# A change to a kernel

A Trainium2 kernel in raw Bass. Each change is traced through the code before it is run; then its result is given, and at the end why.

## The inputs

From the reference program:

~~~python
D_MODEL = 1024
BATCH = 1
SEQ = 512
DEPTH = 1
N_MEM = 256
CONV_CH = D_MODEL
CONV_WIDTH = 31
N_HEADS = 8
HEAD_DIM = D_MODEL // N_HEADS
ATTN_W = N_HEADS * HEAD_DIM
IDX_HEADS = 8
IDX_DIM = 64
TOPK_MAX = 256
Q_BLOCK = 128
X_HEADS = 4
X_HEAD_DIM = 128
X_W = X_HEADS * X_HEAD_DIM
D_FF = 4 * D_MODEL
EPS = 1e-6
IN_SIZES = (CONV_CH, CONV_CH, ATTN_W, ATTN_W, ATTN_W, IDX_HEADS * IDX_DIM, IDX_DIM, IDX_HEADS, D_MODEL, D_MODEL)
IN_WIDTH = sum(IN_SIZES)
ML_HEADS = 4
ML_QK = 64
ML_V = 128
ML_CONV = 4
ML_CHUNK = 64
MLA_HEADS = 8
MLA_NOPE = 64
MLA_ROPE = 32
MLA_V = 64
MLA_Q_RANK = 256
MLA_KV_RANK = 128
ROPE_THETA = 10000.0
D_FF_2 = 4 * D_MODEL
ML_WIDTH = ML_HEADS * ML_V
MLA_WIDTH = MLA_HEADS * MLA_V
MIX_WIDTH = ML_WIDTH + MLA_WIDTH
QK_COLS = 2 * ML_HEADS * ML_QK
GATE_COLS = 2 * ML_HEADS
IN_WIDTH_2 = QK_COLS + 2 * ML_WIDTH + GATE_COLS + MLA_Q_RANK + MLA_KV_RANK + MLA_ROPE
_drawn_inputs = setup_inputs
def setup_inputs(seed=0):
    out = dict(first_inputs(seed))
    for name, value in second_inputs(seed + 1).items():
        if name != "x":
            out[name + "_2"] = value
    return out
def setup_inputs(seed=0):
    import zlib
    import numpy as np
    out = dict(_drawn_inputs(seed))
    spreads = {}
    factors = {'norm_mix_g': 3.359,
     'b_gate': 8.0,
     'conv_ln_g': 5.128,
     'conv_ln_b': 5.342,
     'norm_x_g': 8.0,
     'norm_mem_g': 8.0,
     'conv_b_2': 15.195,
     'q_norm_2': 7.379,
     'kv_norm_2': 2.695,
     'norm_ffn_g': 4.187,
     'ml_head_norm_2': 7.511}
    for name, (base, spread) in spreads.items():
        noise = np.random.default_rng([zlib.crc32(name.encode()), seed]).standard_normal(out[name].shape)
        drawn = base * np.exp(spread * noise) if base else spread * noise
        out[name] = jnp.asarray(drawn.astype(out[name].dtype))
    for name, factor in factors.items():
        out[name] = (out[name] * factor).astype(out[name].dtype)
    return out
~~~

## The kernel

This version passes the check below. Parts that the changes do not touch are left out, as marked.

~~~python
from contextlib import ExitStack
import numpy as np
import concourse.bass as bass
from concourse import mybir
ALU = mybir.AluOpType
ACT = mybir.ActivationFunctionType
AX = mybir.AxisListType
F32 = mybir.dt.float32
F32R = mybir.dt.float32r
I32 = mybir.dt.int32
P = 128
D = 1024
# ... lines 13 to 20 left out
HEADS = 8
# ... lines 22 to 24 left out
XH = 4
ML_HEADS = 4
ML_QK = 64
ML_V = 128
ML_TAPS = 4
MLA_HEADS = 8
# ... lines 31 to 41 left out
STAGES = [("V", 8), ("KI", 1), ("QI", 4), ("MK", 4), ("MV", 4), ("C", 16), ("G", 13), ("ATT", 16),
          ("GL", 3), ("AO", 8), ("CO", 8), ("MX", 8), ("QX", 4), ("OX", 4), ("FF1", 64), ("CQ", 2), ("CKV", 1),
          ("KR", 1), ("QK", 4), ("UQ", 2), ("UKV", 1), ("OA", 1), ("VM", 4), ("OM", 3), ("WO", 8), ("FF2", 64)]
CH = {}
_n = 0
for _name, _count in STAGES:
    CH[_name] = _n
    _n += _count
CHUNKS = _n
OUTS = [("V", 8), ("KI", 1), ("QI", 4), ("MK", 4), ("MV", 2), ("C", 16), ("G", 13), ("ATT", 16),
        ("GL", 3), ("AO", 8), ("CO", 8), ("MX", 8), ("QX", 4), ("OX", 8), ("FF1", 64), ("CQ", 2), ("CKV", 1),
        ("KR", 1), ("QK", 4), ("UQ", 8), ("UKV", 8), ("OA", 1), ("VM", 4), ("OM", 3), ("WO", 11), ("FF2", 68)]
O = {}
_n = 0
for _name, _count in OUTS:
    O[_name] = _n
    _n += _count
DVE_FROM = O["AO"]
# ... lines 60 to 81 left out
CONSTS = [("ident", P), ("ones", P), ("bias", T), ("maskT", P), ("misc", 8)]
# ... lines 83 to 88 left out
EPS_COL, INV_COL, SIGN_COL, ONE_COL = 0, 1, 2, 3
# ... lines 90 to 97 left out
gains_ready gate_step gated gates_done gates_late gates_turned gcols_done hg_hi hg_ready ki_split kr_moved
kv_keys_done kv_odd kv_values_done late_landed ln_added ln_hi ln_inv ln_root ln_scaled ln_silu ln_squared ln_sum
logits_ready mean2 mem_added mem_scaled mem_squared mix_added mix_hi mix_ready ml_conv ml_decay ml_den ml_diag
ml_floor ml_gated ml_hi ml_inv ml_mrow ml_ones ml_out ml_ready ml_root ml_s ml_sT ml_saved ml_scaled ml_sq
ml_turned ml_var norm2 o_gated o_hi o_ready o_scaled o_turned ox_first pT_copied pT_ready p_inv p_ready p_scaled
pad_zeroed post_added post_first post_scaled post_summed pv_done q_moved q_roped q_zeroed qi_split qk_pad
qk_rows_zeroed qk_silu relu_ready res_sq res_sqg rope_done rope_q rope_step row_step rows_done rstd_ready
rt_cols rt_done rt_turned s_masked s_ready scales_ready score_added sines spread_done squares
squares_added ssq_added ssqg_added start_hi start_ready start_scaled stat_ready stat_root tap_done topk_done
topk_step uq_out vm_rows wi_copied wi_turned x2_done x2_gained y_pool y_scaled y_written half_done half_rooted half_sums part_sq part_ssq qk_tanh post_tree post_sq
# ... lines 108 to 115 stand in the diff
TWICE_AT = {5: 0, 16: 1}
Q_ZERO_AT = {3: 0, 12: 1}
KEYS_AT = {0: (1,), 4: (2, 3), 8: (4, 5), 10: (6, 7)}
GATES_AT = 1
EARLY_GATES = 13
# ... lines 121 to 128 left out
def program(nc, stream, xT, memT, cols_in, consts_in, pos_in, out):
    with ExitStack() as ctx:
# ... lines 131 to 169 left out
        table_first = at("table_first", [P, 1], small0 + 416)
        rowinv = at("rowinv", [P, 4], small0 + 320)
        g2g = at("g2g", [P, KB], small0 + 352)
        half_gain = at("half_gain", [P, ML_HEADS], small0 + 384)
        rtcol = at("rtcol", [P, TB], small0 + 448)
        gcols = at("gcols", [P, 2, TB, ML_HEADS], small0 + 2528)
        fcols = at("fcols", [P, TB, ML_HEADS], small0 + 2656)
# ... lines 177 to 208 left out
        ogate = at("ogate", [P, ML_HEADS, T], C0 + 16384)
# ... lines 210 to 212 left out
        v_ml = at("v_ml", [P, TB, ML_HEADS, ML_V + 1], G0 + 16448)
        v_mla = [at(f"v_mla{i}", [P, TB // 2, MLA_HEADS * MLA_V], o) for i, o in enumerate((B0 + 22528, G0 + 24704))]
        qh = at("qh", [P, MLA_HEADS, T], BIAS0)
        kh = at("kh", [P, MLA_HEADS, T], C0)
        gt = at("gt", [P, 6, T], B0)
# ... lines 218 to 231 left out
        mix_hi = [a_hi[:, k, :] for k in range(KB)]
        mix_lo = [a_lo[:, k, :] for k in range(KB)]
        for k, hi, lo in ((4, B0 + 28672, B0 + 30720), (0, B0 + 2048, B0 + 4096), (5, C0 + 26624, C0 + 28672),
                          (6, C0 + 30720, B0 + 10240), (1, G0 + 28800, B0 + 26624), (2, B0 + 6144, B0 + 8192),
                          (3, BIAS0, BIAS0 + 2048), (7, BIAS0 + 4096, BIAS0 + 6144)):
            mix_hi[k] = at(f"mix_hi{k}", [P, T], hi, F32R)[:, :]
            mix_lo[k] = at(f"mix_lo{k}", [P, T], lo, F32R)[:, :]
        o_rows = [at(f"o_rows{p}", [P, TB, P], o) for p, o in enumerate((C0 + 26624, C0, C0 + 4096, C0 + 8192))]
# ... lines 240 to 242 left out
        m_rows = nc.dram_tensor("m_rows", [ML_HEADS, T], F32, kind="Internal").ap()
# ... lines 244 to 247 left out
        ident = con("ident", P)
        ones = con("ones", P)
        eps = con("misc", 1, EPS_COL)
        ps = [ctx.enter_context(nc.psum_tensor(f"bank{i}", [P, 512], F32)) for i in range(8)]
# ... lines 252 to 257 left out
        evac_dve = sem("evac_dve")
# ... lines 259 to 264 left out
        sems = {n: sem(n) for n in SEMAPHORES.split()}
# ... lines 266 to 268 left out
        DSA_G, X_G, MLA_G = 0, HEADS, HEADS + XH
        def keys_of(G, qb):
            return M if X_G <= G < MLA_G else (qb + 1) * P
        def scale_of(G):
            if G < MLA_G:
                return float(P) ** -0.5
            return float(NOPE + ROPE) ** -0.5
        def bias_of(G, qb):
            n = keys_of(G, qb)
            if G < X_G and qb > 0:
                return bias[:, qb, 0:n]
            if G < X_G or G >= MLA_G:
                return con("bias", n, T - n)
            return con("bias", n, 0)
        def out_of(G):
# ... lines 284 to 289 stand in the diff
            return ps[qb // 2][:, 256 * (qb % 2):256 * (qb % 2) + n]
        def ml_norms(b):
            return ps[b][:, :].rearrange("p (t c) -> p t c", t=2)[:, :, ML_V]
        def up_bank(s, g, o0, j):
            if s == 1 and g == 0 and j in (4, 5):
                return j + 2
            return (o0 + j) % RING
        def wo_bank(j):
            return ps[(BESIDE_BANK, 6)[j] if j < 2 else (O["WO"] + j) % RING]
# ... lines 299 to 323 left out
        def _(pool):
            nc.gpsimd.memset(conv_in[:, :, 0:PAD], 0.0).then_inc(sems["pad_zeroed"], 1)
            def remainder(c, j):
                pool.wait_ge(w_hi_done, c + 1)
                nc.gpsimd.tensor_tensor(w_lo[:, j, :], w_raw[:, j, :], w_hi[:, j, :].bitcast(F32),
                                        ALU.subtract).then_inc(w_lo_done, 1)
            last = CH["FF2"] // RING
            mix = CH["WO"] // RING
# ... lines 332 to 335 left out
            pool.wait_ge(sems["pv_done"], 4 * MLA_G)
# ... lines 337 to 345 left out
            for c in range(CH["OA"], CH["OM"]):
                remainder(c, c % RING)
            def second_residual(unit, steps):
                pool.wait_ge(sems["rstd_ready"], 8)
                pool.wait_ge(sems["s_ready"], 4 * MLA_G + unit + 1)
# ... lines 351 to 359 left out
            def ml_lo(h):
                pool.wait_ge(sems["ml_hi"], h + 1)
                if h == 1:
                    pool.wait_ge(sems["rope_done"], MLA_HEADS)
                nc.gpsimd.tensor_tensor(mix_lo[h], hml[:, h % 2, :], mix_hi[h].bitcast(F32), ALU.subtract
# ... lines 365 to 367 left out
            for c in range(CH["OM"], CH["WO"] + 1):
# ... lines 369 to 372 left out
            remainder(CH["WO"] + 1, 1)
# ... lines 374 to 376 left out
            remainder(CH["WO"] + 2, 2)
            ml_lo(2)
            remainder(CH["WO"] + 3, 3)
# ... lines 380 to 383 left out
            def post_add(h, j):
# ... lines 385 to 387 left out
                nc.gpsimd.tensor_tensor(res[:, j, t], res[:, j, t], mixed[:, j, t], ALU.add
# ... lines 389 to 399 left out
            for h in range(2):
                t = slice(h * HT, h * HT + HT)
                for j in POOL_ADDS:
                    pool.wait_ge(sems["y_scaled"], h * KB + j + 1)
                    nc.gpsimd.tensor_tensor(y_out[:, j, t], ffy[:, j, t], res[:, j, t], ALU.add
                                            ).then_inc(sems["y_pool"], 1)
        @block.tensor
        def _(pe):
# ... lines 408 to 413 left out
            def bank_free(o, first=None):
                if (o if first is None else first) >= DVE_FROM + RING:
                    pe.wait_ge(evac_dve, o - RING + 1 - DVE_FROM)
                elif first is not None or RING <= o <= DVE_FROM:
# ... lines 418 to 486 left out
            def attend(G0, n_heads, score, value, hook=None):
# ... lines 488 to 502 left out
                def values_out(n):
                    U, G, qb = 4 * G0 + n, G0 + n // 4, n % 4
                    pe.wait_ge(sems["pT_copied"], U + 1)
                    if qb == 0 and G > 0:
                        pe.wait_ge(sems["o_ready"], G)
# ... lines 508 to 549 left out
            token_major(CH["V"], O["V"], TB, xu_hi, xu_lo, sems["start_ready"], 0, x_scales(0, (3, 2)), first=1)
# ... lines 551 to 633 left out
            pe.wait_ge(evac_act, DVE_FROM)
            ln_total(1)
            for j in range(KB):
                c, o = CH["AO"] + j, O["AO"] + j
                chunk(c, c % RING, o, o % RING, c_hi, c_lo, ready=sems["o_ready"] if j == 0 else None)
# ... lines 639 to 642 left out
            def xq_chunk(h, ks=range(KB)):
                if ks[0] == 0:
                    last = O["QX"] + (h - RING if h < XH - 1 else 0)
                    pe.wait_ge(evac_dve, last + 1 - DVE_FROM)
# ... lines 647 to 655 left out
            def x_score(G, qb, o):
                h = G - X_G
                pe.wait_ge(evac_dve, O["QX"] + h + 1 - DVE_FROM)
# ... lines 659 to 662 left out
            for j in range(XH):
                c = CH["OX"] + j
                pe.wait_ge(w_lo_done, c + 1)
                for r in range(2):
                    o = O["OX"] + 2 * j + r
                    bank_free(o)
                    for k in range(XH):
                        if j == 0 and r == 0:
                            pe.wait_ge(sems["o_ready"], X_G + k + 1)
# ... lines 672 to 711 left out
            for tb in range(TB):
                m = nc.tensor.transpose(ps[6][:, tb * P:(tb + 1) * P], ssq[:, tb * P:(tb + 1) * P], ident)
# ... lines 714 to 754 left out
            def turn_gates():
                pe.wait_ge(evac_dve, O["VM"] - DVE_FROM)
                pe.wait_ge(sems["gates_done"], 1)
                for tb in range(TB):
                    for i, row in enumerate((0, 3)):
                        c = (i * TB + tb) * ML_HEADS
                        m = nc.tensor.transpose(ps[3][:, c:c + ML_HEADS], gt[0:ML_HEADS, row, tb * P:(tb + 1) * P],
                                                ident[0:ML_HEADS, 0:ML_HEADS])
                m.then_inc(sems["gates_turned"], 1)
            def values_step(tb, k):
                c, o = CH["VM"] + k // 2, O["VM"] + tb
                if tb == 0 and k % 2 == 0:
                    pe.wait_ge(w_lo_done, c + 1)
                if k == 0:
                    pe.wait_ge(evac_dve, o - DVE_FROM)
                bank = ps[BESIDE_BANK][:, :]
# ... lines 771 to 775 left out
                if tb == TB - 1 and k % 2 == 1:
                    m.then_inc(chunk_done, 1)
                elif k == KB - 1:
                    m.then_inc(sems["vm_rows"], 1)
            def gate_step(j, k):
# ... lines 781 to 786 stand in the diff
                    if u < TB * KB:
                        values_step(u // KB, u % KB)
                    else:
                        gate_step(u // KB - TB, u % KB)
            shared = ps[3]
            def ml_step(h, st):
# ... lines 793 to 802 left out
                if 4 <= st < 4 + TB:
# ... lines 804 to 806 left out
                    if h == 0:
                        pe.wait_ge(evac_dve, O["VM"] + jb + 1 - DVE_FROM)
                        pe.wait_ge(sems["ml_ones"], 1)
# ... lines 810 to 812 left out
                    for qb in range(jb, TB):
                        m = mm(ml_block(qb, ML_V + 1), part[:, (qb - jb) * P:(qb - jb + 1) * P], v_ml[:, jb, h, :],
                               jb == 0 and qb % 2 == 0, jb == qb and qb % 2 == 1)
                    m.then_inc(sems["ml_out"], 1)
            def ml_turn(h, st):
                if st == 10:
                    pe.wait_ge(sems["ml_scaled"], h + 1)
                    for qb in range(TB):
                        m = nc.tensor.transpose(ps[0][:, qb * P:(qb + 1) * P], ml_rows[:, qb, :], ident)
                    m.then_inc(sems["ml_turned"], 1)
            def ml_hook(n):
# ... lines 824 to 826 left out
                for h in range(ML_HEADS):
                    ml_step(h, n - ML_START - ML_EVERY * h)
            def ml_turns(n):
                for h in range(ML_HEADS):
                    ml_turn(h, n - ML_START - ML_EVERY * h)
            def mla_score(G, qb, o):
                h = G - MLA_G
# ... lines 834 to 837 left out
            U0 = 4 * MLA_G
            def latent_scores(n):
                pe.wait_ge(sems["p_ready"], U0 + n - 1)
                mla_score(MLA_G + n // 4, n % 4, ps[4 + n % 2][:, 0:(n % 4 + 1) * P]).then_inc(sems["s_ready"], 1)
            def latent_turn(n):
                pe.wait_ge(sems["p_ready"], U0 + n + 1)
                pe.wait_ge(sems["pT_copied"], U0 + n)
                for kb in range(n % 4 + 1):
                    r = slice(kb * P, (kb + 1) * P)
                    m = nc.tensor.transpose(ps[6][:, r], probs[:, n % 2, r], ident)
                m.then_inc(sems["pT_ready"], 1)
# ... lines 849 to 866 stand in the diff
            pe.wait_ge(evac_dve, O["OA"] - DVE_FROM)
            pe.wait_ge(sems["rstd_ready"], 8)
            pe.wait_ge(sems["qk_rows_zeroed"], 2)
            latent_scores(0)
            latent_scores(1)
            chunk(c, c % RING, o, o % RING, a_hi, a_lo, ks=range(4, KB))
# ... lines 873 to 886 stand in the diff
            pair_turn(MLA_HEADS // 2 - 1)
            order = (4, 5, 6, 0, 1, 2, 7, 3)
            def wo_step(j, i):
                c, o, k = CH["WO"] + j, O["WO"] + j, order[i]
                if i == 0:
                    pe.wait_ge(w_lo_done, c + 1)
                    if j == 0:
                        pe.wait_ge(evac_dve, O["WO"] - DVE_FROM)
                    elif j == 1:
                        pe.wait_ge(sems["pT_copied"], 4 * (MLA_G + MLA_HEADS))
                    else:
                        bank_free(o)
                if j == 0 and k < ML_HEADS:
                    pe.wait_ge(sems["ml_ready"], k + 1)
                elif j == 0:
                    pe.wait_ge(sems["o_ready"], MLA_G + k - ML_HEADS + 1)
                m = three(wo_bank(j)[:, :], w_slot(w_hi, c % RING, k), w_slot(w_lo, c % RING, k),
                          mix_hi[k], mix_lo[k], i == 0, i == KB - 1)
                if i == KB - 1:
                    m.then_inc(chunk_done, 1)
            for n in range(4 * MLA_HEADS, ML_END):
                ml_hook(n)
                ml_turns(n)
                for u in range(3 * (n - 4 * MLA_HEADS), 3 * (n - 4 * MLA_HEADS) + 3):
# ... lines 911 to 915 left out
            def wo_part(n, ks=range(KB)):
                j, a, b = WO_PARTS[n]
                c, o = CH["WO"] + j, O["WO"] + WO_WHOLE + n
# ... lines 919 to 922 left out
                for k in ks:
                    m = three(ps[o % RING][:, a:b], w_slot(w_hi, c % RING, k), w_slot(w_lo, c % RING, k),
                              mix_hi[k][:, a:b], mix_lo[k][:, a:b], k == 0, k == KB - 1)
# ... lines 926 to 1022 left out
        def _(act):
            A = nc.scalar
            rounded = [0]
            def round_chunk(c, slot, turn):
# ... lines 1027 to 1029 left out
                A.copy(w_hi[:, slot, :], w_raw[:, slot, :]).then_inc(w_hi_done, 1)
# ... lines 1031 to 1035 left out
            def root(n, dst, bank, scale, width=T, sums=None):
# ... lines 1037 to 1040 left out
                A.activation(dst, ps[bank][:, 0:width], ACT.Sqrt, bias=eps, scale=scale).then_inc(sems["stat_root"], 1)
            def empty(c, o, dst, rows=slice(0, P), width=T, row_block=None):
# ... lines 1043 to 1046 left out
                A.copy(dst, ps[o % RING][rows, 0:width]).then_inc(evac_act, 1)
            def attend(G0, n_heads, hook=None, after=None):
# ... lines 1049 to 1057 left out
                def turned(n):
# ... lines 1059 to 1063 left out
                    A.copy(probsT[:, U % 2, r], turned_bank(U)[:, r]).then_inc(sems["pT_copied"], 1)
                def out_hi(G):
                    o, hi, _ = out_of(G)
                    act.wait_ge(sems["pv_done"], 4 * (G + 1))
                    A.copy(hi, o).then_inc(sems["o_hi"], 1)
# ... lines 1069 to 1109 left out
            for k in range(KB):
                act.wait_ge(sems["start_scaled"], k + 1)
                A.copy(a_hi[:, k, :], x_raw[:, k, :]).then_inc(sems["start_hi"], 1)
# ... lines 1113 to 1130 left out
            for j in range(4):
# ... lines 1132 to 1135 left out
                A.copy(qi_parts[high, 2 * j + 1, :], bank[high, :]).then_inc(evac_act, 1)
# ... lines 1137 to 1153 left out
            for j in range(16):
# ... lines 1155 to 1159 left out
                else:
                    A.copy(conv_in[:, j // 2, PAD:PAD + T], ps[o % RING][:, :]).then_inc(evac_act, 1)
# ... lines 1162 to 1167 left out
            def empty_qk(n):
# ... lines 1169 to 1177 left out
                A.copy(dst, ps[n % 2][:, :]).then_inc(evac_act, 1)
# ... lines 1179 to 1189 left out
            act.wait_ge(evac_act, DVE_FROM)
# ... lines 1191 to 1199 left out
            A.activation(ln_rstd[:, :], ps[STAT][:, :], ACT.Sqrt, bias=eps, scale=1.0 / D).then_inc(sems["ln_root"], 1)
            round_to(CH["AO"] + 3)
            def round_conv(k):
                act.wait_ge(sems["ln_silu"], k + 1)
                A.copy(b_hi[:, k, :], conv_io[:, k, :]).then_inc(sems["ln_hi"], 1)
# ... lines 1205 to 1216 left out
            for j in range(KB):
                round_to(CH["CO"] + j)
                act.wait_ge(sems["mix_added"], j + 1)
                A.copy(a_hi[:, j, :], gate_c[:, j, :]).then_inc(sems["mix_hi"], 1)
# ... lines 1221 to 1232 left out
            for j in range(KB):
                round_to(CH["MX"] + j)
                residual(0, 0, j, col("norm_x_g", j), b_hi, (evac_dve, O["MX"] + j + 1 - DVE_FROM))
# ... lines 1236 to 1242 left out
            for j in range(KB):
                round_to(CH["OX"] + j // 2)
                residual(1, 1, j, col("norm_ffn_g", j), a_hi, (evac_dve, O["OX"] + j + 1 - DVE_FROM))
            round_to(CH["FF1"])
            root(3, rstd[:, :], STAT, 1.0 / D)
            def ff_group(name, s, g, last=None, beside=None, upto=2 * KB):
                c0, o0 = CH[name], O[name]
                for j in range(upto):
# ... lines 1251 to 1258 left out
                    if j < KB:
                        f = g * KB + (32 * s + j)
                        act.wait_ge(evac_dve, g * 16 + (o0 + j + 1 - DVE_FROM))
# ... lines 1262 to 1266 left out
                        A.copy(b_hi[:, j, :], ff_f[:, j % 2, :]).then_inc(sems["f_hi"], 1)
# ... lines 1268 to 1275 left out
            act.wait_ge(sems["pv_done"], 4 * MLA_G)
# ... lines 1277 to 1284 left out
            feed_forward("FF1", 0, lambda i, o: residual(
                2, 2, i, g2g[:, i:i + 1], a_hi, (evac_dve, o + 1 - DVE_FROM), gain_g=col("norm_final_g", i)),
# ... lines 1287 to 1291 left out
            A.activation(sq[:, 0, :], sq[:, 0, :], ACT.Sqrt, bias=eps).then_inc(sems["stat_root"], 1)
            round_to(CH["CKV"])
            for i in range(3):
                act.wait_ge(evac_dve, O["CQ"] + i + 1 - DVE_FROM)
                A.activation(cq_sq[:, i, :], cq[:, i, :], ACT.Square).then_inc(sems["cq_squared"], 1)
                round_to(CH["CQ"] + 1 + i)
            act.wait_ge(evac_dve, O["KR"] + 1 - DVE_FROM)
            A.copy(rot[NOPE:NOPE + ROPE, 1, :], krT[96:128, :]).then_inc(sems["kr_moved"], 1)
# ... lines 1300 to 1302 left out
            g4 = slice(0, ML_HEADS)
            A.activation(gt[g4, 0, :], krT[g4, :], ACT.Identity, bias=col("b_gates_2", 0, p1=ML_HEADS)
                         ).then_inc(sems["gate_step"], 1)
            A.copy(gt[g4, 1, :], krT[32:32 + ML_HEADS, :]).then_inc(sems["gate_step"], 1)
            act.wait_ge(sems["gate_step"], 2)
            A.activation(gt[g4, 2, :], gt[g4, 1, :], ACT.Abs, bias=col("b_gates_2", 1, p1=ML_HEADS)
                         ).then_inc(sems["gate_step"], 1)
            act.wait_ge(sems["gate_step"], 3)
            A.activation(gt[g4, 2, :], gt[g4, 2, :], ACT.Exp, scale=-1.0).then_inc(sems["gate_step"], 1)
            act.wait_ge(sems["gate_step"], 4)
            A.activation(gt[g4, 2, :], gt[g4, 2, :], ACT.Ln, bias=con("misc", 1, ONE_COL, p1=ML_HEADS)
                         ).then_inc(sems["gate_step"], 1)
            round_to(CH["QK"] + 1)
            for i in range(3):
                act.wait_ge(sems["cn_scaled"], i + 1)
                A.copy(cn_hi[:, i, :], cq[:, i, :]).then_inc(sems["cn_hi_done"], 1)
            round_to(CH["QK"] + 2)
            round_to(CH["QK"] + 3)
            def open_gate(j):
                act.wait_ge(evac_dve, (O["OA"] if j == 0 else O["OM"] + j - 1) + 1 - DVE_FROM)
# ... lines 1323 to 1327 left out
            for t in range(2):
# ... lines 1329 to 1331 left out
                A.copy(qh[0:NOPE, 4 * t + 1, :], ps[(o + 2) % RING][NOPE:2 * NOPE, :]).then_inc(sems["q_moved"], 1)
                act.wait_ge(chunk_done, c + 1)
                A.copy(qh[0:NOPE, 4 * t + 3, :], ps[(o + 3) % RING][NOPE:2 * NOPE, :]).then_inc(sems["q_moved"], 1)
                act.wait_ge(sems["rope_q"], t + 1)
                if t == 1:
                    for j in range(4):
                        act.wait_ge(sems["kv_keys_done"], j + 1)
                        A.copy(kh[0:NOPE, 2 * j + 1, :], ps[(O["UKV"] + j) % RING][NOPE:2 * NOPE, :]
                               ).then_inc(sems["kv_odd"], 1)
# ... lines 1341 to 1346 stand in the diff
                    if h == 0:
                        act.wait_ge(sems["ml_saved"], 16)
                    else:
                        act.wait_ge(sems["ml_diag"], TB * h)
                        act.wait_ge(sems["ml_decay"], TB * h)
                    act.dma_start(mrow[:, :], m_rows[h:h + 1, :].to_broadcast([P, T])).then_inc(sems["ml_mrow"], 16)
                if 2 <= st < 2 + TB:
# ... lines 1354 to 1359 left out
                    m = A.activation(decay[:, u % 2, 0:P], negm_diag[:, jb, :], ACT.Exp, bias=g)
                    if jb < TB - 1:
                        m = A.activation(decay[:, u % 2, P:T - jb * P], mrow[:, (jb + 1) * P:T], ACT.Exp,
                                         bias=g, scale=-1.0)
                    m.then_inc(sems["ml_decay"], 1)
                if st == 7:
                    act.wait_ge(sems["ml_out"], 4 * (h + 1))
                    for qb in range(TB):
                        m = A.activation(ml_square[:, qb * P:(qb + 1) * P], ml_block(qb, ML_V), ACT.Square,
                                         accum_out=mcol[:, 2, qb:qb + 1])
                    m.then_inc(sems["ml_sq"], 1)
                if st == 8:
                    act.wait_ge(sems["ml_var"], h + 1)
                    A.activation(mcol[:, 3, :], mcol[:, 2, :], ACT.Sqrt).then_inc(sems["ml_root"], 1)
# ... lines 1374 to 1380 stand in the diff
                    act.dma_start(m_rows[:, :], gt[0:ML_HEADS, 4, :]).then_inc(sems["ml_saved"], 16)
                if n == GATES_AT + 1:
                    act.wait_ge(sems["gcols_done"], 1)
                    A.activation(fcols[:, :, :], gcols[:, 1, :, :], ACT.Exp, scale=-1.0).then_inc(sems["floors_done"], 1)
                if n in cast_at:
                    round_to(cast_at[n])
                for h in range(ML_HEADS):
# ... lines 1388 to 1400 left out
                if BESIDE_DONE.get(n - 1, 0) >= TB:
                    open_gate(BESIDE_DONE[n - 1] - TB + 1)
            U0 = 4 * MLA_G
            def latent_exps(n):
# ... lines 1405 to 1408 left out
                A.activation(probs[:, n % 2, r], ps[4 + n % 2][:, r], ACT.Exp, bias=negmax[:, n % 2:n % 2 + 1],
                             scale=-1.0, accum_out=rowsum[:, n % 2:n % 2 + 1]).then_inc(sems["p_ready"], 1)
            def latent_turned(n):
                act.wait_ge(sems["pT_ready"], U0 + n + 1)
                act.wait_ge(sems["pv_done"], U0 + n - 1)
                r = slice(0, (n % 4 + 1) * P)
# ... lines 1415 to 1431 stand in the diff
                ml_hook(n)
            for j in range(WO_WHOLE):
                round_to(CH["WO"] + j)
                residual(3, None, j, None, None, (evac_dve, O["WO"] + j + 1 - DVE_FROM), src=mixed)
            def wo_square(n):
                j, a, b = WO_PARTS[n]
                act.wait_ge(evac_dve, O["WO"] + WO_WHOLE + n + 1 - DVE_FROM)
# ... lines 1439 to 1443 left out
            def half_root(h, n, bank):
                c = slice(2 * h, 2 * h + 2)
                act.wait_ge(sems["half_sums"], n)
                A.activation(ncol[:, c], ps[bank][:, c], ACT.Sqrt, bias=eps, scale=1.0 / D
# ... lines 1448 to 1488 left out
            def end_square(n):
                j, a, b = PARTS[n]
                act.wait_ge(evac_dve, O["FF2"] + 56 + n + 1 - DVE_FROM)
# ... lines 1492 to 1503 left out
        def _(dve):
# ... lines 1505 to 1511 left out
            def spread_columns(c, dst, done):
                for tb in range(TB):
                    m = V.tensor_scalar(dst[:, tb, :], ident, c[:, tb:tb + 1], None, ALU.mult)
# ... lines 1515 to 1519 left out
            def out_lo(G):
                o, hi, lo = out_of(G)
                dve.wait_ge(sems["o_hi"], G + 1)
                V.tensor_tensor(lo, o, hi.bitcast(F32), ALU.subtract).then_inc(sems["o_ready"], 1)
            def attend(G0, n_heads, hook=None):
                n_units = 4 * n_heads
                def mask(n):
# ... lines 1527 to 1533 left out
                    V.tensor_tensor_reduce(o, o, bias_of(G, qb), -scale_of(G), -TAKEN,
                                           ALU.add, ALU.min, negmax[:, b:b + 1]).then_inc(sems["s_masked"], 1)
# ... lines 1536 to 1554 left out
            def split_x(k):
                dve.wait_ge(sems["start_hi"], KB + k + 1)
                V.tensor_tensor(a_lo[:, k, :], x_raw[:, k, :], a_hi[:, k, :].bitcast(F32), ALU.subtract
                                ).then_inc(sems["start_ready"], 1)
            def add_start(k):
# ... lines 1560 to 1562 left out
                V.tensor_tensor(x_sq[:, 0, :], x_sq[:, 0, :], x_sq[:, k, :], ALU.add).then_inc(sems["squares_added"], 1)
# ... lines 1564 to 1566 left out
            V.tensor_scalar(half_gain[:, :], col("ml_head_norm_2", 0, ML_HEADS), 0.5, None, ALU.mult
                            ).then_inc(sems["gains_ready"], 1)
            for k in range(KB):
                dve.wait_ge(sems["start_hi"], k + 1)
                V.scalar_tensor_tensor(out=xu_lo[:, k, :], in0=x_raw[:, k, :], scalar=col("norm_mix_g", k),
                                       in1=xu_hi[:, k, :].bitcast(F32), op0=ALU.mult, op1=ALU.subtract
# ... lines 1573 to 1620 left out
            for n in range(3 * IDX_HEADS):
# ... lines 1622 to 1624 left out
                if h == 0:
                    keys = (qb + 1) * P
                    V.scalar_tensor_tensor(out=s, in0=r, scalar=w, in1=con("bias", keys, T - keys), op0=ALU.mult,
                                           op1=ALU.add).then_inc(sems["score_added"], 1)
# ... lines 1629 to 1652 left out
            with dve.Fori(0, pairs) as r:
# ... lines 1654 to 1659 left out
                for k in range(TAPS):
                    for e in range(2):
# ... lines 1662 to 1664 left out
                        if k == 0:
                            dve.wait_ge(sems["gated"], 2 * r + (e + 1))
                            V.tensor_scalar(acc, u, w, cols[:, bass.ds(2 * r + (COL["conv_b"] + e), 1)],
                                            ALU.mult, ALU.add).then_inc(sems["tap_done"], 1)
# ... lines 1669 to 1743 left out
            for k in range(KB + 2):
                if k < KB:
                    V.scalar_tensor_tensor(out=conv_io[:, k, :], in0=ps[STAT][:, :], scalar=-1.0 / D,
                                           in1=conv_io[:, k, :], op0=ALU.mult, op1=ALU.add).then_inc(sems["centred"], 1)
# ... lines 1748 to 1771 left out
            for j in range(KB):
# ... lines 1773 to 1775 left out
                dve.wait_ge(evac_dve, O["CO"] + j + 1 - DVE_FROM)
                V.tensor_tensor(gate_c[:, j, :], gate_c[:, j, :], gate_a[:, j, :], ALU.add).then_inc(sems["mix_added"], 1)
                dve.wait_ge(sems["mix_hi"], j + 1)
                V.tensor_tensor(a_lo[:, j, :], gate_c[:, j, :], a_hi[:, j, :].bitcast(F32), ALU.subtract
                                ).then_inc(sems["mix_ready"], 1)
            def add_square(e, i):
# ... lines 1782 to 1787 left out
                else:
                    dve.wait_ge(sems["ssq_added"], n)
                    V.tensor_tensor(ssq[:, :], ssq[:, :], sq[:, i % 2, :], ALU.add).then_inc(sems["ssq_added"], 1)
# ... lines 1791 to 1795 left out
            def accumulate(o, t, i, own=True):
                if own:
                    dve.wait_ge(evac_dve, o - DVE_FROM)
                V.tensor_tensor(t[:, i, :], ps_of(o), t[:, i, :], ALU.add).then_inc(evac_dve, 1)
# ... lines 1800 to 1823 left out
            def ff_group(name, s, g, dst, last=None, beside=None, upto=2 * KB):
                c0, o0 = CH[name], O[name]
                for j in range(upto):
# ... lines 1827 to 1841 left out
                    else:
# ... lines 1843 to 1845 left out
                        else:
                            dve.wait_ge(evac_dve, g * 16 + (o0 + j - DVE_FROM))
                            V.tensor_tensor(dst[:, i, :], bank, dst[:, i, :], ALU.add).then_inc(evac_dve, 1)
# ... lines 1849 to 1855 left out
            def last_ff1(i):
# ... lines 1857 to 1861 left out
                else:
                    dve.wait_ge(sems["ssqg_added"], i)
                    V.tensor_tensor(ssq_g[:, :], ssq_g[:, :], sq_g[:, :], ALU.add).then_inc(sems["ssqg_added"], 1)
# ... lines 1865 to 1918 left out
            def qk_tap(pair, k):
                for e, j in enumerate((pair, pair + 2)):
                    if k == 0:
                        dve.wait_ge(evac_dve, O["QK"] + j + 1 - DVE_FROM)
# ... lines 1923 to 1926 left out
                    else:
                        dve.wait_ge(sems["ml_conv"], 2 * ML_TAPS * pair + 2 * (k - 1) + e + 1)
                        V.scalar_tensor_tensor(out=qk_ml[:, j, :], in0=x, scalar=w, in1=qk_ml[:, j, :],
                                               op0=ALU.mult, op1=ALU.add).then_inc(sems["ml_conv"], 1)
# ... lines 1931 to 1942 left out
            g4 = slice(0, ML_HEADS)
# ... lines 1944 to 1959 left out
            chained(V.tensor_tensor_scan(gt[g4, 3, :], gt[g4, 1, :], gt[g4, 5, :], 0.0, ALU.add, ALU.add))
            qk_out(2)
            qk_out(3)
            for t in range(2):
# ... lines 1964 to 1969 left out
                dve.wait_ge(evac_dve, o + 2 - DVE_FROM)
                V.tensor_tensor(qrot[:, t, :], rot[:, 0, :], rot[:, 1, :], ALU.add).then_inc(sems["rope_q"], 1)
# ... lines 1972 to 1986 left out
            def beside_out(i):
                bank = ps[BESIDE_BANK][:, :]
                if i < TB:
                    if i < TB - 1:
                        dve.wait_ge(sems["vm_rows"], i + 1)
                    else:
                        dve.wait_ge(chunk_done, CH["VM"] + TB)
                    dve.wait_ge(sems["rt_cols"], 1)
                    V.tensor_scalar(v_ml[:, i, :, 0:ML_V], bank.rearrange("p (h v) -> p h v", h=ML_HEADS),
                                    rtcol[:, i:i + 1], None, ALU.mult).then_inc(evac_dve, 1)
                else:
                    dve.wait_ge(chunk_done, CH["OM"] + i - TB + 1)
                    gate_out(i - TB + 1, bank)
            def ml_score_step(h, st):
# ... lines 2001 to 2011 left out
                if st == 8:
# ... lines 2013 to 2024 left out
                    V.scalar_tensor_tensor(out=mcol[:, 2, :], in0=mcol[:, 2, :], scalar=1.0 / ML_V,
                                           in1=mcol[:, 1, :], op0=ALU.mult, op1=ALU.add).then_inc(sems["ml_var"], 1)
            def ml_step(h, st):
                hm = hml[:, h % 2, :]
                if st == 1:
# ... lines 2030 to 2032 left out
                    for b in range(TB):
                        V.scalar_tensor_tensor(out=negm_diag[:, b, :], in0=mrow[:, b * P:(b + 1) * P], scalar=-1.0,
                                               in1=con("maskT", P), op0=ALU.mult, op1=ALU.add
                                               ).then_inc(sems["ml_diag"], 1)
                if st == 9:
# ... lines 2038 to 2040 left out
                    for qb in range(TB):
                        m = V.tensor_scalar(ml_rows[:, qb, :], ml_block(qb, ML_V), mcol[:, 3, qb:qb + 1], None, ALU.mult)
# ... lines 2043 to 2049 left out
            def twice_silu(pair, out, x, t, n):
                dve.wait_ge(sems["qk_tanh"], 3 * pair + n + 1)
                V.scalar_tensor_tensor(out=out, in0=t, scalar=1.0, in1=x, op0=ALU.add, op1=ALU.mult
                                       ).then_inc(sems["qk_silu"], 1)
            def ml_first(n):
                if n == GATES_AT:
                    dve.wait_ge(sems["gates_turned"], 1)
                    V.tensor_copy(gcols[:, :, :, :],
                                  ps[3][:, 0:2 * TB * ML_HEADS].rearrange("p (i t h) -> p i t h", i=2, t=TB)
# ... lines 2059 to 2067 left out
                if n in BESIDE_DONE:
                    beside_out(BESIDE_DONE[n])
                for h in range(ML_HEADS):
                    ml_score_step(h, n - ML_START - ML_EVERY * h)
            def ml_rest(n):
                for h in range(ML_HEADS):
# ... lines 2074 to 2085 left out
            U0 = 4 * MLA_G
            def latent_mask(n):
# ... lines 2088 to 2090 left out
                V.tensor_tensor_reduce(o, o, bias_of(MLA_G + n // 4, n % 4), -scale_of(MLA_G), -TAKEN,
                                       ALU.add, ALU.min, negmax[:, n % 2:n % 2 + 1]).then_inc(sems["s_masked"], 1)
# ... lines 2093 to 2096 left out
            def latent_scaled(n):
                dve.wait_ge(sems["p_inv"], U0 + n + 1)
                dve.wait_ge(sems["pv_done"], U0 + n + 1)
                e = MLA_V * (n // 4 % 2)
                V.tensor_scalar(o_rows[n // 8][:, n % 4, e:e + MLA_V], ps[2][:, 0:MLA_V],
# ... lines 2102 to 2129 stand in the diff
            for n in range(4 * MLA_HEADS, ML_END):
                ml_first(n)
                ml_rest(n)
            for j in range(WO_WHOLE):
                dve.wait_ge(chunk_done, CH["WO"] + j + 1)
                V.tensor_copy(mixed[:, j, :], wo_bank(j)[:, :]).then_inc(evac_dve, 1)
                add_square(3, j)
            def wo_out(n):
# ... lines 2138 to 2140 left out
                else:
                    dve.wait_ge(chunk_done, CH["WO"] + j + 1)
                V.tensor_copy(mixed[:, j, a:b], ps[(O["WO"] + WO_WHOLE + n) % RING][:, a:b]).then_inc(evac_dve, 1)
            def wo_add(n):
# ... lines 2145 to 2150 left out
                V.tensor_tensor(ssq[:, a:b], ssq[:, a:b], sq[:, (WO_WHOLE + n) % 2, a:b], ALU.add
                                ).then_inc(sems["part_ssq"], 1)
            def half_spread(h, n):
# ... lines 2154 to 2157 left out
                for tb in range(2 * h, 2 * h + 2):
                    m = V.tensor_scalar(spread[:, tb, :], ident, ncol[:, tb:tb + 1], None, ALU.mult)
                m.then_inc(sems["spread_done"], 1)
            def post_scale(h, j):
# ... lines 2162 to 2166 left out
                if j == 0:
                    dve.wait_ge(sems["x2_done"], KB)
                    dve.wait_ge(sems["post_scaled"], KB * h + 1)
                    V.tensor_tensor(res[:, 0, t], res[:, 0, t], mixed[:, 0, t], ALU.add).then_inc(sems["post_first"], 1)
            def post_split(h, j):
                t = slice(h * HT, h * HT + HT)
                dve.wait_ge(sems["hg_hi"], KB * (3 + h) + j + 1)
                V.scalar_tensor_tensor(out=a_lo[:, j, t], in0=res[:, j, t], scalar=col("norm_pre_mlp_2", j),
                                       in1=a_hi[:, j, t].bitcast(F32), op0=ALU.mult, op1=ALU.subtract
                                       ).then_inc(sems["hg_ready"], 1)
            def weights_lo(c):
# ... lines 2178 to 2180 left out
                V.tensor_tensor(w_lo[:, j, :], w_raw[:, j, :], w_hi[:, j, :].bitcast(F32), ALU.subtract
                                ).then_inc(w_lo_done, 1)
            def post_tree(h):
                t = slice(h * HT, h * HT + HT)
                dve.wait_ge(sems["post_sq"], KB * (h + 1))
                for n, half in enumerate((4, 2, 1)):
                    V.tensor_tensor(mixed[:, 0:half, t], mixed[:, 0:half, t], mixed[:, half:2 * half, t], ALU.add
# ... lines 2188 to 2230 left out
            def add_part(n):
# ... lines 2232 to 2237 left out
                else:
                    dve.wait_ge(sems["part_ssq"], WO_ADDED + added(n - 1))
                    V.tensor_tensor(ssq[:, a:b], ssq[:, a:b], sq[:, n % 2, a:b], ALU.add
                                    ).then_inc(sems["part_ssq"], 1)
            def end_out(n):
# ... lines 2243 to 2248 left out
                dve.wait_ge(evac_dve, o - DVE_FROM)
                V.tensor_tensor(ffy[:, j, a:b], ps[o % RING][:, a:b], ffy[:, j, a:b], ALU.add).then_inc(evac_dve, 1)
# ... lines 2251 to 2257 left out
            def add_last(h, k):
                t = slice(h * HT, h * HT + HT)
                if k not in POOL_ADDS:
                    dve.wait_ge(sems["y_scaled"], h * KB + k + 1)
                    V.tensor_tensor(y_out[:, k, t], ffy[:, k, t], res[:, k, t], ALU.add).then_inc(sems["y_written"], 1)
# ... lines 2263 to 2417 left out
~~~

## The check

Each version is built for the chip and then run in the instruction-level simulator with its race detector on. The run must end, and the outputs must be finite and agree with the reference within bounds. A version can fail by a data race, a semaphore race, a deadlock, NaN or inf, wrong values, a read of memory that it has not written, or a refusal by the build. The simulator fills memory that was never written with NaN and refuses most reads of bytes that still belong to an earlier tile.

## Change 1, to the kernel above

~~~diff
--- before.py
+++ after.py
@@ -108,8 +108,9 @@
 """
 ML_EVERY, ML_START = 7, 3
 ML_END = ML_EVERY * (ML_HEADS - 1) + ML_START + 13
-BESIDE = [3, 3, 2, 4, 4, 4, 4, 3, 3, 2, 0, 2, 2, 2, 1, 1, 2, 1, 2, 1, 1, 1, 2, 1, 2, 1, 1, 1]
-BESIDE_DONE = {2: 0, 4: 1, 6: 2, 9: 3, 15: 4, 21: 5, 27: 6}
+BESIDE = [3, 3, 2, 4, 4, 4, 4, 3, 3, 2, 0, 1, 2, 2, 1, 1, 1, 0, 1, 1, 2, 1, 1, 1, 1, 0, 1, 2, 2, 2, 1]
+PAIR_TURN_AT = {10: 0, 17: 1, 25: 2}
+BESIDE_DONE = {2: 0, 4: 1, 6: 2, 9: 3, 16: 4, 24: 5, 30: 6}
 BESIDE_BANK = 7
 CONV_AT = {0: 0, 4: 1}
 SILU_AT = {4: (0, 2), 14: (1, 3)}
@@ -284,6 +285,8 @@
             if G < X_G:
                 return ps[2][:, :], c_hi[:, G, :], c_lo[:, G, :]
             return ps[2][:, :], xo_hi[:, G - X_G, :], xo_lo[:, G - X_G, :]
+        def pair_bank(p):
+            return ps[BESIDE_BANK if p < MLA_HEADS // 2 - 1 else 2]
         def turned_bank(U):
             return ps[6 + U % 2]
         def ml_block(qb, n):
@@ -781,6 +784,7 @@
                 c, o = CH["OM"] + j, O["OM"] + j
                 if k == 0:
                     pe.wait_ge(evac_dve, o - DVE_FROM)
+                    pe.wait_ge(sems["o_ready"], MLA_G + j)
                 chunk(c, c % RING, None, BESIDE_BANK, a_hi, a_lo, ks=range(k, k + 1))
             def beside(n):
                 for u in range(sum(BESIDE[:n]), sum(BESIDE[:n + 1])):
@@ -849,18 +853,17 @@
             def latent_values(n):
                 h, nk = n // 4, n % 4 + 1
                 pe.wait_ge(sems["pT_copied"], U0 + n + 1)
-                if n % 8 == 0:
-                    pe.wait_ge(sems["o_ready"], MLA_G + n // 8)
-                else:
-                    pe.wait_ge(sems["o_scaled"], n)
+                pe.wait_ge(sems["o_scaled"], n)
                 for kb in range(nk):
                     m = mm(ps[2][:, 0:MLA_V], probsT[:, n % 2, kb * P:(kb + 1) * P],
                            v_mla[kb // 2][:, kb % 2, h * MLA_V:(h + 1) * MLA_V], kb == 0, kb == nk - 1)
                 m.then_inc(sems["pv_done"], 1)
             def pair_turn(p):
                 pe.wait_ge(sems["o_scaled"], 8 * p + 8)
+                if p < MLA_HEADS // 2 - 1:
+                    pe.wait_ge(evac_dve, O["OM"] + p - DVE_FROM)
                 for qb in range(TB):
-                    m = nc.tensor.transpose(ps[2][:, qb * P:(qb + 1) * P], o_rows[p][:, qb, :], ident)
+                    m = nc.tensor.transpose(pair_bank(p)[:, qb * P:(qb + 1) * P], o_rows[p][:, qb, :], ident)
                 m.then_inc(sems["o_turned"], 1)
             c, o = CH["OA"], O["OA"]
             chunk(c, c % RING, o, o % RING, a_hi, a_lo, ks=range(4))
@@ -873,14 +876,11 @@
             for n in range(4 * MLA_HEADS):
                 if n + 2 < 4 * MLA_HEADS:
                     latent_scores(n + 2)
-                turning = n >= 8 and n % 8 == 1
-                if n >= 8 and n % 8 == 2:
-                    latent_values(n - 2)
+                if n in PAIR_TURN_AT:
+                    pair_turn(PAIR_TURN_AT[n])
                 ml_hook(n)
-                if turning:
-                    pair_turn(n // 8 - 1)
                 latent_turn(n)
-                if n >= 1 and not turning:
+                if n >= 1:
                     latent_values(n - 1)
                 ml_turns(n)
             latent_values(4 * MLA_HEADS - 1)
@@ -1341,6 +1341,7 @@
                 for i in range(4):
                     A.copy(qh[rr, 4 * t + i, :], qrot[ROPE * i:ROPE * (i + 1), t, :]).then_inc(sems["q_roped"], 1)
             round_to(CH["UKV"])
+            A.activation(table_first[:, :], eps, ACT.Exp)
             round_to(CH["OA"])
             def ml_step(h, st):
                 if st == -1:
@@ -1374,7 +1375,7 @@
                 if st == 11:
                     act.wait_ge(sems["ml_gated"], h + 1)
                     A.copy(mix_hi[h], hml[:, h % 2, :]).then_inc(sems["ml_hi"], 1)
-            cast_at = {8: CH["VM"] + 1, 9: CH["VM"] + 2, 10: CH["VM"] + 3, 11: CH["OM"], 16: CH["OM"] + 1, 22: CH["OM"] + 2, 28: CH["WO"]}
+            cast_at = {8: CH["VM"] + 1, 9: CH["VM"] + 2, 10: CH["VM"] + 3, 11: CH["OM"], 18: CH["OM"] + 1, 26: CH["OM"] + 2, 32: CH["WO"]}
             def ml_hook(n):
                 if n == 0:
                     act.wait_ge(sems["gates_done"], 1)
@@ -1415,17 +1416,17 @@
                 A.copy(probsT[:, n % 2, r], ps[6][:, r]).then_inc(sems["pT_copied"], 1)
             def pair_hi(p):
                 act.wait_ge(sems["o_turned"], p + 1)
-                A.copy(mix_hi[ML_HEADS + p], ps[2][:, :]).then_inc(sems["o_hi"], 1)
+                A.copy(mix_hi[ML_HEADS + p], pair_bank(p)[:, :]).then_inc(sems["o_hi"], 1)
             latent_exps(0)
             latent_exps(1)
             open_gate(0)
             round_to(CH["VM"])
             for n in range(4 * MLA_HEADS):
-                if n >= 8 and n % 8 == 1:
-                    pair_hi(n // 8 - 1)
                 latent_turned(n)
                 if n + 2 < 4 * MLA_HEADS:
                     latent_exps(n + 2)
+                if n in PAIR_TURN_AT:
+                    pair_hi(PAIR_TURN_AT[n])
                 ml_hook(n)
             pair_hi(MLA_HEADS // 2 - 1)
             for n in range(4 * MLA_HEADS, ML_END):
@@ -2102,28 +2103,25 @@
                                 rowinv[:, n % 4:n % 4 + 1], None, ALU.mult).then_inc(sems["o_scaled"], 1)
             def pair_lo(p):
                 dve.wait_ge(sems["o_hi"], MLA_G + p + 1)
-                V.tensor_tensor(mix_lo[ML_HEADS + p], ps[2][:, :], mix_hi[ML_HEADS + p].bitcast(F32), ALU.subtract
+                V.tensor_tensor(mix_lo[ML_HEADS + p], pair_bank(p)[:, :], mix_hi[ML_HEADS + p].bitcast(F32), ALU.subtract
                                 ).then_inc(sems["o_ready"], 1)
             latent_mask(0)
             latent_mask(1)
             chained(V.tensor_tensor(gt[g4, 0, :], gt[g4, 0, :], gt[g4, 3, :], ALU.subtract))
             chained(V.tensor_tensor_scan(gt[g4, 4, :], gt[g4, 5, :], gt[g4, 0, :], 0.0, ALU.add, ALU.max))
-            V.tensor_tensor(gt[g4, 3, :], gt[g4, 3, :], gt[g4, 4, :], ALU.add).then_inc(sems["gates_done"], 1)
+            V.memset(v_ml[:, :, :, ML_V:ML_V + 1], 1.0).then_inc(sems["ml_ones"], 1)
             dve.wait_ge(chunk_done, CH["OA"] + 1)
             gate_out(0, ps_of(O["OA"]))
-            V.memset(v_ml[:, :, :, ML_V:ML_V + 1], 1.0).then_inc(sems["ml_ones"], 1)
+            V.tensor_tensor(gt[g4, 3, :], gt[g4, 3, :], gt[g4, 4, :], ALU.add).then_inc(sems["gates_done"], 1)
             for n in range(4 * MLA_HEADS):
                 latent_inverse(n)
                 if n + 2 < 4 * MLA_HEADS:
                     latent_mask(n + 2)
-                turning = n >= 8 and n % 8 == 1
-                if n >= 8 and n % 8 == 2:
-                    latent_scaled(n - 2)
-                if turning:
-                    pair_lo(n // 8 - 1)
                 ml_first(n)
-                if n >= 1 and not turning:
+                if n >= 1:
                     latent_scaled(n - 1)
+                if n in PAIR_TURN_AT:
+                    pair_lo(PAIR_TURN_AT[n])
                 ml_rest(n)
             latent_scaled(4 * MLA_HEADS - 1)
             pair_lo(MLA_HEADS // 2 - 1)
~~~

### Trace

1. Hunks in diff order.
 - `BESIDE` is respaced, `BESIDE_DONE` becomes 16/24/30, and `PAIR_TURN_AT = {10:0, 17:1, 25:2}` is new.
 - `pair_bank(p)` is bank 7 for pairs 0 to 2 and bank 2 for pair 3.
 - `gate_step` gains a wait on `o_ready` for `MLA_G + j`.
 - `latent_values` always waits `o_scaled >= n`. `pair_turn` waits `evac_dve` and writes `pair_bank(p)`.
 - The PE loop moves the pair turns and drops the "turning" delays.
 - ACT gains an Exp into `table_first`, and `cast_at` moves to 18/26/32. `pair_hi` reads `pair_bank` and is placed after `latent_exps`.
 - DVE: `pair_lo` reads `pair_bank`, `ml_ones` and `gates_done` trade places, and the loop matches the others.

2. Sums of `BESIDE`. Trips 0 to 9 give 3+3+2+4+4+4+4+3+3+2 = 32 = TB*KB, and trip 10 gives 0. From trip 11 the running total is 1,3,5,6,7,8 at n=16, 8 at 17, then 9,10,12,13,14,15,16 at n=24, 16 at 25, then 17,19,21,23,24 at n=30. The total is 56 = 32 + 3*8. `BESIDE_DONE` at 16, 24 and 30 coincides with 8, 16 and 24 gate steps. The zero trips 10, 17 and 25 are the pair-turn trips. Counts agree.

3. Bank 2 without the old `o_ready` wait. `latent_values(8)` overwrites `ps[2][:, 0:MLA_V]` after `o_scaled >= 8`, so `latent_scaled(7)` has read it. Pairs 0 to 2 no longer use bank 2. Pair 3 turns into bank 2 after `o_scaled >= 32`, when all values have been read. Closed.

4. Can the turns deadlock? `pair_turn(0)` at n=10 needs `o_scaled >= 8`, which `latent_scaled(7)` gives in DVE trip 8. `pair_turn(1)` at 17 needs 16, given in DVE trip 16. `pair_turn(2)` at 25 needs 24, given in trip 24. The evac waits for OM+0, OM+1 and OM+2 are met by `beside_out(3)`, `(4)` and `(5)` in trips 9, 16 and 24. Each producer lies in an earlier trip. No cycle shows.

5. Does a pair turn overwrite a gate or value sum in bank 7? For p=0 the wait covers all four VM outputs. For p=1 it covers gate chunk OM+0, and for p=2 OM+1. These are the bank's preceding contents, so that side is ordered.

6. The other side: does the next gate chunk overwrite a pair before it is read? The code in `gate_step` is `pe.wait_ge(evac_dve, o - DVE_FROM)` and `pe.wait_ge(sems["o_ready"], MLA_G + j)`, with j = `u // KB - TB`. The first gate unit is u=32, so j = 4-4 = 0, and it is issued in trip 11. MLA_G = HEADS + XH = 12. The twelve earlier heads raise `o_ready` to 12 through `out_lo`. `pair_lo(0)` makes it 13, as `wo_step` also states with `MLA_G + k - ML_HEADS + 1` for k=4. The wait of 12 is therefore already met before pair 0 is turned. The evac wait is also already met, being the same value `pair_turn(0)` waited for.

7. Does anything else hold PE back? Between `pair_turn(0)` and `gate_step(0, 0)` the printed PE waits are:
 - `latent_turn(10)`: `p_ready >= U0+11` and `pT_copied >= U0+10`;
 - `latent_values(9)`: `pT_copied >= U0+10` and `o_scaled >= 9`;
 - `latent_scores(13)`: `p_ready >= U0+12`.
 
 ACT trip 10 runs `latent_turned(10)`, `latent_exps(12)`, then `pair_hi(0)`. Those give `pT_copied` U0+11 and `p_ready` U0+13, so even these predecessors of `pair_hi(0)` are not waited for. On DVE, `pair_lo(0)` follows `latent_scaled(9)`, which raises `o_scaled` to 10, while PE has asked only for 9. `latent_values(10)`, which asks for 10, comes after `ml_hook(11)`, and 10 would still not cover the subtract after it.

8. Could the weight wait supply the order? Chunk OM is 181. With four slots, the placement of the casts (VM+1 at n=8, while VM+1 itself is already used in trip 0) shows `round_to` running three chunks ahead. So OM is rounded near n=8, before `pair_hi(0)`. The middle of `round_to`, `chunk`, the head of `ml_hook` and part of PE `ml_step` are left out; the visible DVE and ACT placement offers no increment after `pair_lo(0)` that trip 11 needs for its gate step.

9. What the accesses are. `pair_hi(0)` reads all of `ps[7]` on ACT and `pair_lo(0)` reads it again on DVE, both quadrants and columns in full. `gate_step(0, 0)` writes the same bank through `chunk(..., BESIDE_BANK, ...)`, its first matmul overwriting the transposed rows. The Trainium skill's PSUM page says that two engines in one bank and quadrant at once raise a collision, and that a semaphore must guard the bank. A later read would also take gate sums for pair 0.

10. A middle trip: pair 1 is turned at n=17 and gate j=1 starts at n=18, asking `o_ready >= 13`. That is `pair_lo(0)`; pair 1 is 14. Pair 2 at 25 and gate j=2 at 26 ask 14 where pair 2 gives 15. The new wait trails by one pair each time.

11. Cast schedule. With the three-ahead reading, n=18 rounds 185 after OM+0 finished at 16, n=26 rounds 186 after 24, and n=32 rounds 187 after 30. `ml_hook` still runs through n=36. The Pool order of `ml_lo(2)` (ACT trip 28) before `remainder(WO + 3)` agrees. Closed.

12. Smaller places. `table_first` is one fp32 per partition, and the Exp reads the constant `eps`. `ml_ones` writes only column ML_V of `v_ml`, disjoint from `0:ML_V`. `gates_done` now follows `gate_out(0, ...)`, whose needs are chunk OA and ACT's `open_gate(0)`, and ACT reaches that before waiting `gates_done` in `ml_hook(0)`. `mix_hi[5]` shares C0+26624 with `o_rows[0]`, but pair 1 is rounded after pair 0 was turned. None fails.

13. Forecast: the only fault found is the unordered reuse of bank 7 by the gate matmuls after a pair turn, first at trip 11. It comes from a threshold already met, so the order is missing on every schedule, and the race detector is expected to report it before any value comparison.

Verdict before the run: it fails with a data race (chance of passing: 5 in 100).

### Result

The version failed with a data race.

~~~text
PsumBankConflict: PSUM bank conflict (core 0): Activation READ(bank7) and the earlier PE WRITE(bank7) both use PSUM bank 7, partitions 0-31, and nothing orders them: the earlier instruction is PE instruction #4736 and engine Activation is only synchronized with PE instructions through #4730.
Prior Instruction I-5142 :  PE Matmult out=[dt.float32@bank7_set:[[512, 128], [1, 512]]] in=[dt.float32r@a_hi_52_set:[[4096, 128], [1, 512]], dt.float32r@w_lo_51_set+1024:[[4096, 128], [1, 128]]] start_tensor_calc=False stop_tensor_calc=False tile_size=(128, 128) tile_position=(0, 0) 
Current Instruction I-9127 : ACT TensorCopy wait:S[o_turned]>=1 out=[dt.float32r@mix_hi4_146_set:[[512, 128], [1, 512]]] in=[dt.float32@bank7_set:[[512, 128], [1, 512]]]  update:S[o_hi]++1
Prior Instruction Traceback:
  File 
~~~

## Trying a fix

Step 6 found it. The ACT read is `pair_hi(0)`, waiting `o_turned>=1`; PE #4736 is a gate matmul, beyond #4730, the last PE instruction ordered with ACT. Gate j must wait for pair j's `pair_lo`, count `MLA_G + j + 1`; this one line serves all three pairs.

~~~diff
--- before.py
+++ after.py
@@ -785,5 +785,5 @@
                 if k == 0:
                     pe.wait_ge(evac_dve, o - DVE_FROM)
-                    pe.wait_ge(sems["o_ready"], MLA_G + j)
+                    pe.wait_ge(sems["o_ready"], MLA_G + j + 1)
                 chunk(c, c % RING, None, BESIDE_BANK, a_hi, a_lo, ks=range(k, k + 1))
             def beside(n):
~~~

Gate j now follows both reads of pair j, since `pair_lo` itself waits for `pair_hi`. The counts 13, 14 and 15 come from trips 10, 17 and 25, while the gates start in trips 11, 18 and 26. `pair_lo(0)` needs only PE work of trip 10 or earlier, as far as printed, so no deadlock shows. A second fault hidden by the first, perhaps around left-out lines, is the remaining risk. Chance of passing: 88 in 100.

The patched version passed the check.

The passing run confirms the order for all three pairs and shows no second fault behind the first; the patched version was not run on a chip. The patch cures the fault: each gate chunk now follows the last read of its pair. The wait stands in PE's own stream, so the PE work behind it waits as well.

## Why change 1 failed

The rule stands in the message and on the Trainium skill's PSUM page: two engines on one bank and quadrant need a semaphore between them. Before the change the pairs were turned in bank 2, and `latent_values` waited there for `o_ready` at `MLA_G + n // 8`. With n = 8 that already asks for 13, the count of pair 0. In `gate_step` the index j is the pair's own number, so the same form falls one short.

By that page a collision on trn2 raises an error and spoils reads, and an early gate write would replace pair data; on a chip the run could end in that error or with wrong values (not run).

The trace in hindsight. The forecast was right, by the right cause. Step 6 decided it, step 7 closed the other printed routes by which PE might have been held, and step 10 showed the same lag for pairs 1 and 2. The list in step 7 is not complete: `ml_hook(10)` comes after `pair_turn(0)` and runs `ml_step(0, 7)`, whose printed waits are `evac_dve` at `O["VM"] + jb + 1 - DVE_FROM` and `ml_ones >= 1`. With `jb` at most 3, the first asks no more than `pair_turn(0)` already asked, and DVE raises `ml_ones` before its loop, so neither holds PE for pair 0. Step 12 names `open_gate(0)` as a need of `gate_out(0, ...)`; as far as printed the need runs the other way, since `open_gate(0)` waits until `evac_dve` counts OA, whose bank is passed to `gate_out(0, ...)`. The body of `gate_out` is left out. The counts of step 2 and the chunk number of step 8 hold when recounted. Steps 8 and 11 rested on the left-out body of `round_to`; for step 8 the message settles that nothing orders the ACT read against the gate matmul. The patched version keeps the new cast schedule, table load and `gates_done` order, so within the simulator none of them fails.

To carry over. When a change makes two users share a PSUM bank, check that each overwrite is ordered after every read of the current contents, by the last reader's own increment or by one ordered after it; a threshold of base + j is one short when reader j raises the counter to base + j + 1.
